# A change to a kernel

A Trainium2 kernel in raw Bass. Each change is traced through the code before it is run; then its result is given, and at the end why.

## The inputs

From the reference program:

~~~python
D_MODEL = 1024
BATCH = 1
SEQ = 1024
DEPTH = 1
HEAD_DIM = 64
N_SB_HEADS = 6
DIL_GROUPS = ((128, 1), (512, 4), (2048, 16))
HG = 2
N_DIL_HEADS = HG * len(DIL_GROUPS)
N_X_HEADS = 4
N_MEM = 256
D_FF = 2816
N_BUCKETS = 32
MAX_DISTANCE = 2048
Q_BLOCK = 128
EPS = 1e-6
N_BRANCH = 3
SB_W = N_SB_HEADS * HEAD_DIM
DIL_W = N_DIL_HEADS * HEAD_DIM
DIL_OUT_W = HG * HEAD_DIM
X_W = N_X_HEADS * HEAD_DIM
IN_COLS = 3 * SB_W + 3 * DIL_W + X_W + N_BRANCH * D_MODEL
kernel_name = "hybrid_gated_stickbreak_dilated_memory_macaron"
_drawn_inputs = setup_inputs
def setup_inputs(seed: int = 0) -> dict:
    key = jax.random.key(seed)
    ks = jax.random.split(key, 24)
    f32 = jnp.float32
    def w(k, shape, fan_in, mult=1.0):
        return jax.random.normal(k, shape, f32) * (mult * fan_in ** -0.5)
    def gain(k, shape):
        return 1.0 + 0.05 * jax.random.normal(k, shape, f32)
    return {
        "x": jax.random.normal(ks[0], (BATCH, SEQ, D_MODEL), f32),
        "mem": jax.random.normal(ks[1], (BATCH, N_MEM, D_MODEL), f32),
        "rel_bias": 0.2 * jax.random.normal(ks[2], (N_BUCKETS, N_DIL_HEADS), f32),
        "ffn1_norm": gain(ks[3], (DEPTH, D_MODEL)),
        "ffn1_w_gu": w(ks[4], (DEPTH, D_MODEL, 2 * D_FF), D_MODEL),
        "ffn1_w_down": w(ks[5], (DEPTH, D_FF, D_MODEL), D_FF),
        "mix_norm": gain(ks[6], (DEPTH, D_MODEL)),
        "mem_norm": gain(ks[7], (DEPTH, D_MODEL)),
        "w_in": w(ks[8], (DEPTH, D_MODEL, IN_COLS), D_MODEL),
        "w_mem_kv": w(ks[9], (DEPTH, D_MODEL, 2 * X_W), D_MODEL),
        "dil_q_gain": gain(ks[10], (DEPTH, HEAD_DIM)),
        "dil_k_gain": gain(ks[11], (DEPTH, HEAD_DIM)),
        "x_q_gain": gain(ks[12], (DEPTH, HEAD_DIM)),
        "x_k_gain": gain(ks[13], (DEPTH, HEAD_DIM)),
        "w_br_sb": w(ks[14], (DEPTH, SB_W, D_MODEL), SB_W),
        "w_br_dil": w(ks[15], (DEPTH, DIL_OUT_W, D_MODEL), DIL_OUT_W),
        "w_br_x": w(ks[16], (DEPTH, X_W, D_MODEL), X_W),
        "w_out": w(ks[17], (DEPTH, D_MODEL, D_MODEL), D_MODEL),
        "ffn2_norm": gain(ks[18], (DEPTH, D_MODEL)),
        "ffn2_w_gu": w(ks[19], (DEPTH, D_MODEL, 2 * D_FF), D_MODEL),
        "ffn2_w_down": w(ks[20], (DEPTH, D_FF, D_MODEL), D_FF),
    }
def setup_inputs(seed=0):
    import zlib
    import numpy as np
    out = dict(_drawn_inputs(seed))
    spreads = {}
    factors = {'rel_bias': 26.037,
     'ffn1_norm': 2.728,
     'mem_norm': 8.0,
     'dil_q_gain': 8.0,
     'dil_k_gain': 8.0,
     'x_q_gain': 8.0,
     'x_k_gain': 8.0,
     'ffn2_norm': 3.089}
    for name, (base, spread) in spreads.items():
        noise = np.random.default_rng([zlib.crc32(name.encode()), seed]).standard_normal(out[name].shape)
        drawn = base * np.exp(spread * noise) if base else spread * noise
        out[name] = jnp.asarray(drawn.astype(out[name].dtype))
    for name, factor in factors.items():
        out[name] = (out[name] * factor).astype(out[name].dtype)
    return out
~~~

## The kernel

This version passes the check below. Parts that the changes do not touch are left out, as marked.

~~~python
from contextlib import ExitStack
import numpy as np
import concourse.bass as bass
from concourse import mybir
P = 128
D = 1024
S = 1024
DT = D // P
FF = 2816
FT = FF // P
MEM = 256
MB = MEM // P
HD = 64
HS, HDL, HX = 6, 6, 4
NG = 3
EPS = 1e-6
NEG = -1e30
GT = 2
NGRP = FT // GT
NRAW, NW = 2, 3
AHEAD = 2
# ... lines 22 to 27 left out
U_DIL = U_QX + 2
U_MERGE = U_DIL + 9
U_OUT = U_MERGE + 4 * DT
U_FFN2 = U_OUT + DT
# ... lines 32 to 41 stand in the diff
ACT = mybir.ActivationFunctionType
AX = mybir.AxisListType
PROJ = [("norm", MEM), ("norm", MEM), ("turn", MEM), ("turn", MEM)]
PROJ += [("copy", S), ("copy", S), ("turn", S)] * 3
PROJ += [("norm", S)] * 2 + [("norm", S)] * 6 + [("turn", S)] * 3
PR_SB, PR_QX, PR_DIL = 4, 13, 15
PR_BESIDE = PR_SB + 3
def count_before(kinds, n):
    return sum(k in kinds for k, _ in PROJ[:n])
# ... lines 51 to 63 left out
def beside_products(s):
    for n, start in SB_BESIDE.items():
# ... lines 66 to 72 stand in the diff
    ctx = ExitStack()
    with ctx:
        base = -(-nc.sbuf_base // 64) * 64
        def at(name, off, shape, dt=F32):
            return nc.alloc_sbuf_tensor_at(name, shape, dt, offset=base + off)
        def sem(name):
            return ctx.enter_context(nc.semaphore(name))
        K = 1024
        XT = 0
# ... lines 82 to 84 left out
        MISC = WL + 4 * K * NW
        AR = MISC + 7936
# ... lines 87 to 93 left out
        ident, _, _, ones, head_ones, causal, neg_mask = (cst[:, i, :] for i in range(7))
        mkT = at("mkT", MISC + 3584, [P, 2, MEM])
# ... lines 96 to 115 stand in the diff
        glu = at("glu", AR + 40 * K, [P, 2, S])
        sq = at("sq", AR + 56 * K, [P, 2, S])
        acc = at("acc", AR + 64 * K, [P, S])
        rB = at("rB", AR + 68 * K, [P, S])
# ... lines 120 to 122 left out
        o_dil = at("o_dil", AR + 12 * K, [P, S])
# ... lines 124 to 132 left out
        sum_lo = at("sum_lo", AR + 20 * K, [P, S], F32R)
        tri_ones = at("tri_ones", MISC + 512, [P, 2, P], F32R)
        sb_a = at("sb_a", XT + 24 * K, [P, 2, S])
# ... lines 136 to 144 stand in the diff
        oM_hi = at("oM_hi", XT, [P, BR, S], F32R)
        oM_lo = at("oM_lo", AR + 24 * K, [P, BR, S], F32R)
        gate = at("gate", AR + 48 * K, [P, 3, S])
        merged = at("merged", AR, [P, 6, S])
        merged2 = at("merged2", XT + 24 * K, [P, 2, S])
        x_back = at("x_back", AR + 24 * K, [P, DT, S])
# ... lines 151 to 157 stand in the diff
        consts_ready = sem("consts_ready")
# ... lines 159 to 165 stand in the diff
        sq_done, acc_done, ss_done = sem("sq_done"), sem("acc_done"), sem("ss_done")
        ln_done, rstd_done, newton = sem("ln_done"), sem("rstd_done"), sem("newton")
        h_hi_done, h_ready = sem("h_hi_done"), sem("h_ready")
        gate_scaled, up_scaled, silu_done = sem("gate_scaled"), sem("up_scaled"), sem("silu_done")
        glu_done, a_hi_done, a_ready = sem("glu_done"), sem("a_hi_done"), sem("a_ready")
        down_done, down_added = sem("down_done"), sem("down_added")
        pr_copied, pr_sq_done = sem("pr_copied"), sem("pr_sq_done")
        pr_aux, pr_ln, pr_rstd, pr_newton, pr_final = (sem(f"pr_{n}") for n in ("aux", "ln", "rstd", "newton", "final"))
        x_kept, x_back_in = sem("x_kept"), sem("x_back_in")
        sb_z, sb_abs, sb_exp, sb_ln = sem("sb_z"), sem("sb_abs"), sem("sb_exp"), sem("sb_ln")
        sb_soft, sb_sp_ready, sb_sum_ready = sem("sb_soft"), sem("sb_sp_ready"), sem("sb_sum_ready")
# ... lines 177 to 184 stand in the diff
        o_hi_done, o_split = sem("o_hi_done"), sem("o_split")
        mg_scaled, gate_done, gated, gated_sum = sem("mg_scaled"), sem("gate_done"), sem("gated"), sem("gated_sum")
        br_done = sem("br_done")
        mg_hi_done, mg_split = sem("mg_hi_done"), sem("mg_split")
        x_added = sem("x_added")
        y_turned, y_ready, y_out = sem("y_turned"), sem("y_ready"), sem("y_out")
        def after(eng, s, value):
            if not isinstance(value, int) or value > 0:
                eng.wait_ge(s, value)
        def at_turn(k, i, step=BODY):
            return k if i is None else step * i + k
        def o_tile(i):
            return o_sb[:, i, :] if i < 3 else o_dil[:, :] if i == 3 else o_x[:, i - 4, :]
        def merged_tile(m):
            return merged[:, m, :] if m < 6 else merged2[:, m - 6, :]
        def v_dil(g):
            return d_v[:, g] if g < 2 else d_v2
# ... lines 202 to 216 left out
        def sum_count(s):
            head, i = divmod(s, 8)
            return head * 13 + (1 + 2 * i if i < 7 else 13)
        def sums_before(s):
# ... lines 221 to 234 stand in the diff
            sp.dma_start(rel[0:32, :], rel_bias).then_inc(rel_in, 16)
            sp.dma_start(oh[:], onehot).then_inc(onehot_in, 16)
            sp.dma_start(m_nat[:], mem.rearrange("(b p) d -> p b d", p=P)).then_inc(mem_in, 16)
            sp.dma_start(cst[:], consts).then_inc(cst_in, 16)
            sp.dma_start(hg_raw[:], head_gains).then_inc(hgain_in, 16)
# ... lines 240 to 255 left out
        def _(pool):
# ... lines 257 to 264 left out
            for s in range(48):
# ... lines 266 to 277 left out
                nc.gpsimd.tensor_copy(sb_sum[:, a:b], sb_l[:, s % 2, a:b]).then_inc(sb_sum_ready, 1)
# ... lines 279 to 284 stand in the diff
            def split_hi(k, i=None):
                if i is None and k >= UNITS:
                    return
                act.wait_ge(raw_in[k % NRAW], 16 * (at_turn(k // NRAW, i, BODY // NRAW) + 1))
                after(act, unit_done, at_turn(k, i) - NW + 1)
                nc.scalar.activation(w_hi[:, k % NW].rearrange("p a b -> p (a b)"), raw[:, k % NRAW, :],
                                     ACT.Copy).then_inc(hi_done, 1)
# ... lines 292 to 322 left out
            def proj_square(n):
                kind, w = PROJ[n]
# ... lines 325 to 329 left out
            def proj_rstd(n):
                kind, w = PROJ[n]
# ... lines 332 to 354 left out
            act.wait_ge(consts_ready, 2)
            nc.scalar.activation(m_rs[:], m_ss[:], ACT.Ln, bias=eps_d[:, 0:1]).then_inc(m_rs_done, 1)
            act.wait_ge(m_rs_done, 1)
            nc.scalar.activation(m_rs[:], m_rs[:], ACT.Exp, scale=-0.5).then_inc(m_rs_done, 1)
            split_hi(0)
            split_hi(1)
# ... lines 361 to 370 stand in the diff
                for k in (2 * n, 2 * n + 1):
                    act.wait_ge(xT_done, k + 1)
                    gain_hi(k, 0)
                proj_rstd(n)
# ... lines 375 to 380 stand in the diff
                act.wait_ge(down_added, DT * (NGRP - 1) + k + 1)
                gain_hi(k, 1)
                square(1, k)
            split_hi(U_FFN1 + FFN_UNITS - 1 + AHEAD)
            act.wait_ge(h_ready, 16)
            act.wait_ge(sq_done, 16)
# ... lines 387 to 400 stand in the diff
                if s >= 2:
# ... lines 402 to 405 left out
                nc.scalar.activation(sb_l[:, s % 2, a:], sb_l[:, s % 2, a:], ACT.Exp, scale=-1.0).then_inc(sb_exp, 1)
# ... lines 407 to 427 left out
            def x_exp(n):
                act.wait_ge(xa_sub, n + 1)
# ... lines 430 to 437 stand in the diff
                    proj_square(p - 1)
                if 0 < n < 9:
                    split_hi(proj_unit(p) + AHEAD)
                if n < 8:
                    for b in range(MB):
                        act.wait_ge(xa_turned, 2 * n + b + 1)
                        after(act, xa_pv, n)
                        nc.scalar.activation(x_pT[:, b, :], ps[:, 1, 512 * b:512 * b + 512], ACT.Copy).then_inc(xa_pT, 1)
                if n:
# ... lines 447 to 473 stand in the diff
            act.wait_ge(unit_done, U_MERGE + 4 * DT - 1)
            for m in range(DT):
# ... lines 476 to 478 left out
                nc.scalar.activation(h_hi[:, m, :], merged_tile(m), ACT.Copy).then_inc(mg_hi_done, 1)
# ... lines 480 to 493 left out
            for m in range(DT):
# ... lines 495 to 505 stand in the diff
                if i is None and k >= UNITS:
# ... lines 507 to 560 left out
            def ffn(f, u0, finish=None):
                t0, g0, u1 = FT * f, NGRP * f, u0 + 2 * GT
# ... lines 563 to 573 left out
            def proj_copy(n):
                kind, w = PROJ[n]
                pr_sq, pr_rs, pr_vT = pr_mem if n < PR_SB else pr_x
                dve.wait_ge(unit_done, proj_unit(n) + 1)
                src = ps[:, proj_pair(n), 0:w]
# ... lines 579 to 585 stand in the diff
                                                   op0=ALU.mult, op1=ALU.mult).then_inc(pr_copied, 1)
                else:
                    nc.vector.tensor_tensor(to, src, rB[:], ALU.mult).then_inc(pr_copied, 1)
            def proj_final(n):
                kind, w = PROJ[n]
                pr_sq, pr_rs, pr_vT = pr_mem if n < PR_SB else pr_x
                i, a = count_before(("norm",), n), aux_before(n)
                src = ps[:, aux_pair(n), 0:w]
# ... lines 594 to 607 left out
            def projections(n0, n1):
# ... lines 609 to 612 left out
                    proj_copy(n)
# ... lines 614 to 624 stand in the diff
            dve.wait_ge(gains_ready, 5)
# ... lines 626 to 636 stand in the diff
                                        g32[:, 3, k:k + 1], None, ALU.mult).then_inc(mT_done, 1)
            split_lo(0)
            split_lo(1)
            for k in range(DT):
# ... lines 641 to 649 stand in the diff
                    dve.wait_ge(x_turned, k + 1)
                    nc.vector.tensor_copy(xT[:, k, :], ps[:, k % 2, :]).then_inc(xT_done, 1)
                split_lo(n + AHEAD)
                for k in (2 * n, 2 * n + 1):
# ... lines 654 to 660 stand in the diff
            def x_subtract(n):
# ... lines 662 to 664 left out
                nc.vector.tensor_reduce(x_max[:], z, AX.X, ALU.max).then_inc(xa_max, 1)
# ... lines 666 to 723 left out
            for n in range(10):
# ... lines 725 to 735 left out
                if 0 < n < 9:
                    split_lo(proj_unit(p) + AHEAD)
                if n + 1 < 8:
# ... lines 739 to 788 stand in the diff
                        after(dve, gated_sum, 2 * (m - 1) + b)
                    else:
                        after(dve, gated, 3 * (m - 1) + 1)
                    nc.vector.tensor_tensor(gate[:, b, :], ps[:, b, :], rB[:], ALU.mult).then_inc(mg_scaled, 1)
# ... lines 793 to 796 left out
                for b in range(3):
                    pair = (3, 0, 1)[b]
# ... lines 799 to 803 left out
                    to = merged_tile(m) if b == 0 else gate[:, b, :]
# ... lines 805 to 823 left out
        def _(pe):
            def mm(o, a, b, start, stop):
                return pe.matmul(o, a, b, start=start, stop=stop, skip_group_check=True)
            def product(pair, slot, hi, lo, width, tiles=DT, w0=0, there=None, k0=0, k1=None):
                halves = [(c, min(c + 512, width)) for c in range(0, width, 512)]
                for k in range(k0, tiles if k1 is None else k1):
                    if there:
                        there(k)
                    first, final = k == 0, k == tiles - 1
                    for c, d in halves:
                        mm(ps[:, pair, c:d], w_hi[:, slot, w0 + k, :], hi(k)[:, c:d], first, False)
                        mm(ps[:, pair, c:d], w_hi[:, slot, w0 + k, :], lo(k)[:, c:d], False, False)
                    for c, d in halves:
                        last = mm(ps[:, pair, c:d], w_lo[:, slot, w0 + k, :], hi(k)[:, c:d], False, final)
                return last
            def hh(k):
                return h_hi[:, k, :]
            def hl(k):
# ... lines 842 to 849 left out
            def down(g, k, slot, i=None, finish=None):
                pe.wait_ge(split_done, at_turn(k, i) + GT)
                pe.wait_ge(a_ready, at_turn(GT * g, i, 2 * GT) + GT)
                for m in range(DT):
                    pair = 2 + m % 2
# ... lines 855 to 869 left out
            def ffn(f, u0, r, finish=None):
                t0, g0, u1 = FT * f, NGRP * f, u0 + 2 * GT
# ... lines 872 to 892 left out
            def proj(n, hi, lo, there=None, k0=0, k1=DT):
                kind, w = PROJ[n]
# ... lines 895 to 905 left out
            def proj_aux(n):
                kind, w = PROJ[n]
                pr_sq, pr_rs, pr_vT = pr_mem if n < PR_SB else pr_x
                i, a, to = count_before(("norm",), n), aux_before(n), aux_pair(n)
# ... lines 910 to 924 left out
            def projections(n0, n1, hi, lo, there=None):
                for n in range(n0, n1):
                    proj(n, hi, lo, there if n == n0 else None)
                    if n == n0:
                        norm_sum(1)
# ... lines 930 to 945 stand in the diff
                for b in range(MB):
                    last = pe.transpose(ps[:, k // 4, (k % 4) * MEM + b * P:(k % 4) * MEM + (b + 1) * P],
                                        m_nat[:, b, k * P:(k + 1) * P], ident)
# ... lines 949 to 959 stand in the diff
                for k in (2 * n, 2 * n + 1):
# ... lines 961 to 969 left out
            def sb_scores(s):
                head, j = s // 8, 7 - s % 8
# ... lines 972 to 991 left out
            def sb_values(s):
                head, j = s // 8, 7 - s % 8
# ... lines 994 to 1042 left out
            def x_values(n):
                h = n // 2
                r = (h % 2) * HD
                for mb in range(MB):
                    pe.wait_ge(xa_pT, 2 * n + mb + 1)
# ... lines 1048 to 1065 stand in the diff
                if n:
                    proj(PR_DIL + n, hh, hl, k1=DT // 2)
# ... lines 1068 to 1074 left out
                if n < 8:
                    x_values(n)
# ... lines 1077 to 1117 stand in the diff
                        pe.wait_ge(mg_scaled, 3 * m)
                    product(b, (u + b) % NW, hh, hl, S).then_inc(unit_done, 1)
                pe.wait_ge(split_done, u + 4)
                if m == 0:
                    pe.wait_ge(o_split, BR)
# ... lines 1123 to 1137 left out
            def y_turn(m):
# ... lines 1139 to 1143 left out
                for b in range(8):
                    last = pe.transpose(ps[:, m % 2, b * P:(b + 1) * P], xT[:, m, b * P:(b + 1) * P], ident)
                last.then_inc(y_turned, 1)
# ... lines 1147 to 1163 stand in the diff
        return dist
    f = np.float32
# ... lines 1166 to 1178 stand in the diff
    tiles = [i == j, -1.0 * (i >= j), -one, one, i // HD == j // HD, i < j, NEG * (i >= j)]
    return np.ascontiguousarray(np.stack([np.asarray(t, np.float32) for t in tiles], axis=1))
# ... lines 1181 to 1202 left out
def kernel(**inputs):
# ... lines 1204 to 1207 left out
    arrays = {
# ... lines 1209 to 1213 left out
        "head_gains": np.stack([np.tile(a[n][0], 2) for n in ("dil_q_gain", "dil_k_gain", "x_q_gain", "x_k_gain")], axis=1),
# ... lines 1215 to 1225 left out
~~~

## The check

Each version is built for the chip and then run in the instruction-level simulator with its race detector on. The run must end, and the outputs must be finite and agree with the reference within bounds. A version can fail by a data race, a semaphore race, a deadlock, NaN or inf, wrong values, a read of memory that it has not written, or a refusal by the build. The simulator fills memory that was never written with NaN and refuses most reads of bytes that still belong to an earlier tile.

## Change 1, to the kernel above

~~~diff
--- before.py
+++ after.py
@@ -32,10 +32,13 @@
 UNITS = U_FFN2 + FFN_UNITS
 BR = (HS * HD + 2 * HD + HX * HD) // P
 BR_OF = ((0, 3), (3, 4), (4, 6))
-STRIP = 15 * P
-G2_AT, G0_AT, G1_AT = 0, 8 * P, 10 * P
 DIL = ((128, 1), (512, 4), (2048, 16))
-TOE = 1152
+RES, NAT = 3 * P, 2 * P
+DN = 32
+TOE = 1408
+TOE_KINDS = ((2, 0, 8, 256, 0), (1, 0, 8, 256, 256), (1, -4, 8, 256, 512), (1, 4, 8, 256, 768), (0, 128, 1, 384, 1024))
+BIAS_AT = ((0, 0, P), (1, P, P), (2, 2 * P, P), (0, 3 * P, P), (3, 4 * P, P), (1, 5 * P, P), (4, 6 * P, 2 * P))
+BIAS_W = 8 * P
 F32 = mybir.dt.float32
 F32R = mybir.dt.float32r
 ALU = mybir.AluOpType
@@ -66,7 +69,6 @@
         if 0 <= s - start < len(K_TILES) - 1:
             return n, K_TILES[s - start], K_TILES[s - start + 1]
     return None
-TOE_PAIR = (2, 3, 0, 1)
 def bank_pieces(lo, hi):
     return [(a, b) for a, b in ((lo, min(hi, 512)), (max(lo, 512), hi)) if a < b]
 def layer(nc, x, mem, weights, gains, head_gains, rel_bias, consts, onehot, out):
@@ -96,20 +98,20 @@
         mv = at("mv", MISC + 3584 + 2048, [P, MB, MEM])
         sm = MISC + 3584 + 4096
         g32 = at("g32", sm, [P, 4, DT])
-        small = at("small", sm + 128, [P, 26])
+        small = at("small", sm + 128, [P, 22])
         hg, m_ss, m_rs, x_max, x_den, x_rden = (small[:, i:i + w] for i, w in ((0, 4), (4, MB), (6, MB), (8, 4), (12, 4), (16, 4)))
-        eps_d, eps_h, b_max, b_nmax, b_den, b_rden = (small[:, i:i + 1] for i in range(20, 26))
+        eps_d, eps_h = (small[:, i:i + 1] for i in range(20, 22))
         x_nat = at("x_nat", HH, [P, DT, 8, P])
         g_raw = at("g_raw", AR + 50 * K, [P, 4, DT])
         hg_raw = at("hg_raw", AR + 50 * K + 128, [P, 4])
         m_nat = at("m_nat", HL, [P, MB, D])
         m_sq = at("m_sq", HL + 8 * K, [P, D])
         mT = at("mT", HL + 12 * K, [P, DT, MEM])
-        oh = at("oh", AR + 32 * K, [33, NG * TOE])
+        oh = at("oh", AR + 32 * K, [33, TOE])
         mT_hi = at("mT_hi", AR, [P, DT, MEM], F32R)
         mT_lo = at("mT_lo", AR + 8 * K, [P, DT, MEM], F32R)
         rel = at("rel", AR + 16 * K, [33, 6])
-        toe = at("toe", AR + 17 * K, [2, NG * TOE])
+        toe = at("toe", AR + 17 * K, [2, TOE])
         a_hi = at("a_hi", AR, [P, 2 * GT, S], F32R)
         a_lo = at("a_lo", AR + 16 * K, [P, 2 * GT, S], F32R)
         silu = at("silu", AR + 32 * K, [P, 2, S])
@@ -136,9 +138,19 @@
         d_qk = at("d_qk", XT, [P, 6, S])
         d_v = at("d_v", XT + 24 * K, [P, 2, 8, P])
         d_v2 = at("d_v2", AR + 32 * K, [P, 8, P])
-        bias = at("bias", AR + 36 * K, [P, 2, STRIP])
-        d_p = at("d_p", AR + 52 * K, [P, 2, STRIP])
-        d_pT = at("d_pT", AR + 24 * K, [P, 3, 512])
+        bias = at("bias", AR + 36 * K, [P, 2, BIAS_W])
+        d_p = at("d_p", AR + 52 * K, [P, 3, RES])
+        d_pT = at("d_pT", AR + 24 * K, [P, 3, RES])
+        d_st = at("d_st", AR + 57 * K, [P, 2, 2, 2, 8])
+        d_st0 = at("d_st0", AR + 57 * K + 256, [P, 2, 2, 8])
+        d_low = at("d_low", AR + 57 * K + 384, [P, 2, 8])
+        d_w = at("d_w", AR + 57 * K + 448, [P, 2, 2, 8])
+        d_den = at("d_den", AR + 57 * K + 576, [P, 2, 2, 8])
+        d_tot = at("d_tot", AR + 57 * K + 704, [P, 2, 8])
+        d_rtot = at("d_rtot", AR + 57 * K + 768, [P, 2, 8])
+        d_f = at("d_f", AR + 57 * K + 832, [P, 2, 2, 8])
+        d_fB = at("d_fB", AR + 60 * K, [P, 2, S])
+        d_o0 = at("d_o0", AR + 52 * K, [P, S])
         x_q = at("x_q", AR + 48 * K, [P, 2, S])
         x_p = at("x_p", AR + 24 * K, [P, 4, MEM])
         x_pT = at("x_pT", AR + 28 * K, [P, MB, 512])
@@ -151,7 +163,10 @@
         y_nat = at("y_nat", HH, [P, 8, D])
         ps = ctx.enter_context(nc.psum_tensor("ps", [P, 4, 1024], F32))
         x_keep = nc.dram_tensor("x_keep", (P, DT * S), F32, kind="Internal").ap()
-        toe_keep = nc.dram_tensor("toe_keep", (2, P, NG * TOE), F32, kind="Internal").ap()
+        toe_row = nc.dram_tensor("toe_row", (2, TOE), F32, kind="Internal").ap()
+        toe_keep = nc.dram_tensor("toe_keep", (2, P, TOE), F32, kind="Internal").ap()
+        d_st_keep = nc.dram_tensor("d_st_keep", (2, 2, S), F32, kind="Internal").ap()
+        d_f_keep = nc.dram_tensor("d_f_keep", (2, 2, S), F32, kind="Internal").ap()
         x_in = [sem(f"x_in{i}") for i in range(8)]
         mem_in, cst_in, gain_in, hgain_in = sem("mem_in"), sem("cst_in"), sem("gain_in"), sem("hgain_in")
         onehot_in, rel_in = sem("onehot_in"), sem("rel_in")
@@ -159,7 +174,8 @@
         gains_ready = sem("gains_ready")
         raw_in = [sem(f"raw_in{i}") for i in range(NRAW)]
         hi_done, split_done, unit_done = sem("hi_done"), sem("split_done"), sem("unit_done")
-        toe_done, toe_kept, toe_out, bias_in = sem("toe_done"), sem("toe_kept"), sem("toe_out"), [sem("bias_in0"), sem("bias_in1")]
+        toe_done, toe_kept, toe_out, toe_spread = sem("toe_done"), sem("toe_kept"), sem("toe_out"), sem("toe_spread")
+        bias_in = [sem("bias_in0"), sem("bias_in1")]
         m_ss_done, m_rs_done, m_scaled = sem("m_ss_done"), sem("m_rs_done"), sem("m_scaled")
         m_turned, mT_done, mT_hi_done, mT_split = sem("m_turned"), sem("mT_done"), sem("mT_hi_done"), sem("mT_split")
         x_turned, xT_done = sem("x_turned"), sem("xT_done")
@@ -177,8 +193,11 @@
         tri_ready, sb_sum_hi, sb_sum_split, sb_sp_hi, sb_sp_split = (
             sem(n) for n in ("tri_ready", "sb_sum_hi", "sb_sum_split", "sb_sp_hi", "sb_sp_split"))
         sb_cum, sb_a_ready, sb_av, sb_o = sem("sb_cum"), sem("sb_a_ready"), sem("sb_av"), sem("sb_o")
-        d_z, d_biased, d_negmax, d_exp, d_rden, d_prob = (sem(f"d_{n}") for n in ("z", "biased", "negmax", "exp", "rden", "prob"))
-        d_turned, d_pT_ready, d_pv, d_o, d_gap = (sem(f"d_{n}") for n in ("turned", "pT_ready", "pv", "o", "gap"))
+        d_z, d_biased, d_exp, d_turned, d_pT_ready, d_pv, d_o = (
+            sem(f"d_{n}") for n in ("z", "biased", "exp", "turned", "pT_ready", "pv", "o"))
+        d_st_out, d_st_in, d_f_out, d_f_in = (sem(f"d_{n}") for n in ("st_out", "st_in", "f_out", "f_in"))
+        d_lowest, d_gaps, d_weighed, d_dens, d_total, d_inverse, d_factor, d_mixed = (
+            sem(f"d_{n}") for n in ("lowest", "gaps", "weighed", "dens", "total", "inverse", "factor", "mixed"))
         xa_z, xa_max, xa_sub, xa_exp, xa_sum, xa_rden, xa_prob = (
             sem(f"xa_{n}") for n in ("z", "max", "sub", "exp", "sum", "rden", "prob"))
         xa_turned, xa_pT, xa_pv, xa_o = (sem(f"xa_{n}") for n in ("turned", "pT", "pv", "o"))
@@ -221,14 +240,25 @@
             return s - -(-s // 8)
         def bank(i):
             return ps[:, i // 2, (i % 2) * 512:(i % 2) * 512 + 512]
-        def ps_flat(lo, hi):
-            return ps[:, 0:2, :].rearrange("p a b -> p (a b)")[:, lo:hi]
-        chunks = []
-        for n in range(16):
-            blocks = dilated_plan(n % 8)[1]
-            chunks += [(n, blocks[c:c + 4], c == 0, c + 4 >= len(blocks)) for c in range(0, len(blocks), 4)]
-        def chunks_before(n):
-            return sum(c[0] < n for c in chunks)
+        def by_residue(a):
+            return a.rearrange("q (p e r) -> q r e p", e=2, r=4)
+        def from_residue(a):
+            return a.rearrange("q (r e p) -> q p e r", r=4, e=2)
+        def in_slots(a):
+            return a.rearrange("q (r e p) -> q r e p", r=4, e=2)
+        def is_residue(n):
+            return n >= PR_DIL and (n - PR_DIL) % 3 > 0
+        def d_width(n):
+            i = n % 16
+            return RES if i < 8 else NAT if i > 8 else P
+        def d_bias(n):
+            i = n % 16
+            a = i % 2 * RES if i < 8 else BIAS_W - d_width(n)
+            return bias[:, n // 16, a:a + d_width(n)]
+        def d_stat(kind, n):
+            head, i = divmod(n, 16)
+            c = i % 2 * 4 + i // 2 if i < 8 else i - 8
+            return d_st[:, kind, i // 8, head, c:c + 1]
         block = ctx.enter_context(nc.Block())
         @block.sync
         def _(sp):
@@ -279,6 +309,19 @@
                 if j < 7:
                     nc.gpsimd.tensor_tensor(sb_sum[:, b:], sb_sum[:, b:], sb_l[:, s % 2, b:],
                                             ALU.add).then_inc(sb_sum_ready, 1)
+            pool.wait_ge(d_exp, DN)
+            for kind in range(2):
+                for hh in range(2):
+                    pool.dma_start(d_st_keep[kind, hh].rearrange("(b p) -> p b", p=P), d_st[:, kind, 1, hh, :],
+                                   allow_slow_non_contiguous=True).then_inc(d_st_out, 16)
+            pool.wait_ge(d_st_out, 64)
+            pool.dma_start(d_st0[:], d_st_keep.rearrange("k h (p c) -> p k h c", c=8)).then_inc(d_st_in, 16)
+            pool.wait_ge(d_factor, 2)
+            pool.dma_start(d_f_keep.rearrange("g h (p c) -> p g h c", c=8), d_f[:]).then_inc(d_f_out, 16)
+            pool.wait_ge(d_f_out, 16)
+            for hh in range(2):
+                pool.dma_start(d_fB[hh * HD:(hh + 1) * HD, :, :],
+                               d_f_keep[:, hh, :].unsqueeze(0).to_broadcast([HD, 2, S])).then_inc(d_f_in, 16)
             square_sums(2)
         @block.scalar
         def _(act):
@@ -361,10 +404,8 @@
             for k in range(DT):
                 act.wait_ge(mT_done, k + 1)
                 nc.scalar.activation(mT_hi[:, k, :], mT[:, k, :], ACT.Copy).then_inc(mT_hi_done, 1)
-            act.wait_ge(toe_kept, NG + 1)
-            for hh in range(2):
-                act.dma_start(toe_keep[hh:hh + 1, :, :], toe[hh:hh + 1, :].unsqueeze(1).to_broadcast([1, P, NG * TOE])
-                              ).then_inc(toe_out, 16)
+            act.wait_ge(toe_kept, 2)
+            act.dma_start(toe_row[:, :], toe[:, :]).then_inc(toe_out, 16)
             for n in range(PR_SB):
                 proj_square(n)
                 split_hi(n + AHEAD)
@@ -375,6 +416,9 @@
                 for k in (2 * n, 2 * n + 1):
                     square(0, k)
             rstd(0)
+            act.wait_ge(toe_out, 16)
+            for hh in range(2):
+                act.dma_start(toe_keep[hh], toe_row[hh:hh + 1, :].to_broadcast([P, TOE])).then_inc(toe_spread, 16)
             ffn(0, U_FFN1)
             act.preload_act_table_set("natural_log_exp_and_others")
             for k in range(DT):
@@ -387,14 +431,14 @@
             act.dma_start(x_keep[:, :], xT[:, :, :].rearrange("p k s -> p (k s)")).then_inc(x_kept, 16)
             rstd(1)
             def load_bias(hh):
-                for g, c, w, x0 in dilated_windows():
-                    src = bass.AP(toe_keep.tensor, (hh * P * NG + g) * TOE + x0, [[NG * TOE - 1, P], [1, w]])
+                for kind, c, w in BIAS_AT:
+                    src = bass.AP(toe_keep.tensor, hh * P * TOE + TOE_KINDS[kind][4] + P - 1, [[TOE - 1, P], [1, w]])
                     act.dma_start(bias[:, hh, c:c + w], src).then_inc(bias_in[hh], 16)
-            def d_evacuate(c):
-                w = len(chunks[c][1]) * P
-                act.wait_ge(d_turned, c + 1)
-                after(act, d_pv, c - 2)
-                nc.scalar.activation(d_pT[:, c % 3, 0:w], bank(4 + c % 3)[:, 0:w], ACT.Copy).then_inc(d_pT_ready, 1)
+            def d_evacuate(n):
+                w = d_width(n)
+                act.wait_ge(d_turned, n + 1)
+                after(act, d_pv, n - 2)
+                nc.scalar.activation(d_pT[:, n % 3, 0:w], bank(2 + n % 2)[:, 0:w], ACT.Copy).then_inc(d_pT_ready, 1)
             def sb_explog(s):
                 a = (7 - s % 8) * P
                 act.wait_ge(sb_z, s + 1)
@@ -430,8 +474,9 @@
                 nc.scalar.activation(x_p[:], x_p[:], ACT.Exp).then_inc(xa_exp, 1)
             x_exp(0)
             act.wait_ge(sb_o, 6)
-            act.wait_ge(toe_out, 32)
+            act.wait_ge(toe_spread, 32)
             load_bias(0)
+            load_bias(1)
             for n in range(10):
                 p = PR_DIL + n
                 if n:
@@ -447,27 +492,27 @@
                     proj_rstd(p - 1)
                 if n + 1 < 8:
                     x_exp(n + 1)
-            act.wait_ge(xa_o, 8)
-            load_bias(1)
-            at_chunk = 0
-            for n in range(16):
-                segs, blocks = dilated_plan(n % 8)
-                lo, hi = segs[0][0], segs[-1][1]
-                act.wait_ge(d_negmax, n + 1)
-                after(act, d_rden, n)
-                nc.scalar.activation(d_p[:, n % 2, lo:hi], d_p[:, n % 2, lo:hi], ACT.Exp, bias=b_nmax[:, 0:1],
-                                     accum_out=b_den[:, 0:1]).then_inc(d_exp, 1)
-                for c in range(chunks_before(n - 1), chunks_before(n)) if n else ():
-                    d_evacuate(c)
-            for c in range(chunks_before(15), len(chunks)):
-                d_evacuate(c)
-            act.wait_ge(d_o, 4)
-            for i in range(BR):
+            for n in range(DN):
+                w = d_width(n)
+                act.wait_ge(d_biased, n + 1)
+                nc.scalar.activation(d_p[:, n % 3, 0:w], d_p[:, n % 3, 0:w], ACT.Exp, bias=d_stat(0, n), scale=-1.0,
+                                     accum_out=d_stat(1, n)).then_inc(d_exp, 1)
+                if n:
+                    d_evacuate(n - 1)
+            d_evacuate(DN - 1)
+            act.wait_ge(d_gaps, 2)
+            nc.scalar.activation(d_w[:].rearrange("p g h c -> p (g h c)"), d_w[:].rearrange("p g h c -> p (g h c)"),
+                                 ACT.Exp).then_inc(d_weighed, 1)
+            split_hi(U_MERGE + AHEAD)
+            for i in (0, 1, 2, 4, 5, 3):
+                if i == 3:
+                    act.wait_ge(d_o, 1)
                 nc.scalar.activation(oM_hi[:, i, :], o_tile(i), ACT.Copy).then_inc(o_hi_done, 1)
             for m in range(DT):
                 u = U_MERGE + 4 * m
                 for b in range(3):
-                    split_hi(u + b + AHEAD)
+                    if m or b:
+                        split_hi(u + b + AHEAD)
                     act.wait_ge(mg_scaled, 3 * m + b + 1)
                     nc.scalar.activation(gate[:, b, :], gate[:, b, :], ACT.Sigmoid).then_inc(gate_done, 1)
                 split_hi(u + 3 + AHEAD)
@@ -495,11 +540,6 @@
                 act.wait_ge(y_turned, m + 1)
                 nc.scalar.activation(y_nat[:, :, m * P:(m + 1) * P], ps[:, m % 2, :].rearrange("p (b c) -> p b c", c=P),
                                      ACT.Copy).then_inc(y_ready, 1)
-        def d_out(dve, n):
-            hh, b = divmod(n, 8)
-            dve.wait_ge(d_pv, chunks_before(n + 1))
-            nc.vector.tensor_copy(o_dil[hh * HD:hh * HD + HD, (b - 3) * P:(b + 1) * P],
-                                  bank(7)[hh * HD:hh * HD + HD, :]).then_inc(d_o, 1)
         @block.vector
         def _(dve):
             def split_lo(k, i=None):
@@ -579,7 +619,9 @@
                 if kind == "turn":
                     after(dve, pr_aux, aux_before(n))
                 to = pr_vT[:, 0:w] if kind == "turn" else proj_dest(n)
-                if n < PR_SB:
+                if is_residue(n):
+                    nc.vector.tensor_tensor(in_slots(to), by_residue(src), by_residue(rB[:]), ALU.mult).then_inc(pr_copied, 1)
+                elif n < PR_SB:
                     nc.vector.tensor_copy(to, src).then_inc(pr_copied, 1)
                 elif kind == "copy" and (n - PR_SB) % 3 == 0:
                     nc.vector.scalar_tensor_tensor(out=to, in0=src, scalar=HD ** -0.5, in1=rB[:],
@@ -614,11 +656,13 @@
                 proj_final(n1 - 1)
             nc.vector.memset(eps_d[:], D * EPS).then_inc(consts_ready, 1)
             nc.vector.memset(eps_h[:], HD * EPS).then_inc(consts_ready, 1)
-            nc.vector.memset(rel[32:33, :], NEG).then_inc(consts_ready, 1)
+            nc.vector.memset(rel[32:33, :], -NEG).then_inc(consts_ready, 1)
+            dve.wait_ge(rel_in, 16)
+            nc.vector.tensor_scalar(rel[0:32, :], rel[0:32, :], -1.0, None, ALU.mult).then_inc(consts_ready, 1)
             dve.wait_ge(gain_in, 16)
             nc.vector.tensor_scalar(g32[:], g_raw[:], float(D) ** 0.5, None, ALU.mult).then_inc(gains_ready, 1)
             dve.wait_ge(hgain_in, 16)
-            nc.vector.tensor_scalar(hg[:, 0:1], hg_raw[:, 0:1], 1.0, None, ALU.mult).then_inc(gains_ready, 1)
+            nc.vector.tensor_scalar(hg[:, 0:1], hg_raw[:, 0:1], -1.0, None, ALU.mult).then_inc(gains_ready, 1)
             nc.vector.tensor_scalar(hg[:, 1:2], hg_raw[:, 1:2], 8.0, None, ALU.mult).then_inc(gains_ready, 1)
             nc.vector.tensor_scalar(hg[:, 2:3], hg_raw[:, 2:3], 1.0, None, ALU.mult).then_inc(gains_ready, 1)
             nc.vector.tensor_scalar(hg[:, 3:4], hg_raw[:, 3:4], 8.0, None, ALU.mult).then_inc(gains_ready, 1)
@@ -626,11 +670,9 @@
             dve.wait_ge(m_rs_done, 2)
             for b in range(MB):
                 nc.vector.tensor_scalar(m_nat[:, b, :], m_nat[:, b, :], m_rs[:, b:b + 1], None, ALU.mult).then_inc(m_scaled, 1)
-            def keep_toe(q):
-                dve.wait_ge(toe_done, q + 1)
-                nc.vector.tensor_copy(toe[:, q * TOE:q * TOE + 1024], ps[0:2, TOE_PAIR[q], :]).then_inc(toe_kept, 1)
-            keep_toe(0)
-            keep_toe(1)
+            dve.wait_ge(toe_done, 1)
+            nc.vector.tensor_copy(toe[:, 0:1024], ps[0:2, 2, :]).then_inc(toe_kept, 1)
+            nc.vector.tensor_copy(toe[:, 1024:TOE], ps[0:2, 3, 0:TOE - 1024]).then_inc(toe_kept, 1)
             for k in range(DT):
                 dve.wait_ge(m_turned, k // 4 + 1)
                 nc.vector.tensor_scalar(mT[:, k, :], ps[:, k // 4, (k % 4) * MEM:(k % 4 + 1) * MEM],
@@ -641,9 +683,6 @@
                 dve.wait_ge(mT_hi_done, k + 1)
                 nc.vector.tensor_tensor(mT_lo[:, k, :], mT[:, k, :], mT_hi[:, k, :].bitcast(F32),
                                         ALU.subtract).then_inc(mT_split, 1)
-            keep_toe(2)
-            nc.vector.tensor_copy(toe[:, :].rearrange("p (g n) -> p g n", g=NG)[:, :, 1024:TOE],
-                                  ps[0:2, TOE_PAIR[3], 0:NG * P].rearrange("p (g n) -> p g n", g=NG)).then_inc(toe_kept, 1)
             for n in range(PR_SB):
                 proj_copy(n)
                 for k in (2 * n, 2 * n + 1):
@@ -654,7 +693,7 @@
                     gain_lo(0, k, 0)
                 proj_final(n)
             newton_rstd(0)
-            dve.wait_ge(toe_out, 32)
+            dve.wait_ge(toe_out, 16)
             ffn(0, U_FFN1, lambda m: gain_lo(1, m - 1, 1) if m else None)
             gain_lo(1, DT - 1, 1)
             newton_rstd(1)
@@ -739,50 +778,56 @@
                     x_subtract(n + 1)
                 if n:
                     proj_final(p - 1)
-            gap_done = 0
-            for n in range(16):
-                hh, b = divmod(n, 8)
-                segs, blocks = dilated_plan(b)
-                lo, hi = segs[0][0], segs[-1][1]
-                if b == 0:
-                    dve.wait_ge(bias_in[hh], 16 * 7)
+            for n in range(DN):
+                w = d_width(n)
+                if n == 0:
+                    dve.wait_ge(bias_in[0], 16 * len(BIAS_AT))
+                    dve.wait_ge(bias_in[1], 16 * len(BIAS_AT))
                 dve.wait_ge(d_z, n + 1)
-                if n > 1:
-                    dve.wait_ge(d_turned, chunks_before(n - 1))
-                if n:
-                    dve.wait_ge(d_exp, n)
-                if len(segs) == 1:
-                    nc.vector.tensor_tensor_reduce(d_p[:, n % 2, lo:hi], ps_flat(lo, hi), bias[:, hh, lo:hi], 1.0, -3e38,
-                                                   ALU.add, ALU.max, b_max[:, 0:1]).then_inc(d_biased, 1)
-                else:
-                    for c, d in segs:
-                        nc.vector.tensor_tensor(d_p[:, n % 2, c:d], ps_flat(c, d), bias[:, hh, c:d], ALU.add).then_inc(d_gap, 1)
-                    nc.vector.memset(d_p[:, n % 2, segs[0][1]:segs[1][0]], NEG).then_inc(d_gap, 1)
-                    gap_done += 3
-                    dve.wait_ge(d_gap, gap_done)
-                    nc.vector.tensor_reduce(b_max[:, 0:1], d_p[:, n % 2, lo:hi], AX.X, ALU.max).then_inc(d_biased, 1)
-                dve.wait_ge(d_biased, n + 1)
-                nc.vector.tensor_scalar(b_nmax[:], b_max[:], -1.0, None, ALU.mult).then_inc(d_negmax, 1)
-                dve.wait_ge(d_exp, n + 1)
-                after(dve, d_prob, n)
-                nc.vector.reciprocal(b_rden[:], b_den[:]).then_inc(d_rden, 1)
-                dve.wait_ge(d_rden, n + 1)
-                nc.vector.tensor_scalar(d_p[:, n % 2, lo:hi], d_p[:, n % 2, lo:hi], b_rden[:, 0:1], None,
-                                        ALU.mult).then_inc(d_prob, 1)
-                if n % 4 == 1 and n > 1:
-                    d_out(dve, n - 2)
-            d_out(dve, 15)
+                after(dve, d_turned, n - 2)
+                nc.vector.tensor_tensor_reduce(d_p[:, n % 3, 0:w], ps[:, 0, n % 2 * 512:n % 2 * 512 + w], d_bias(n), 1.0, 3e38,
+                                               ALU.add, ALU.min, d_stat(0, n)).then_inc(d_biased, 1)
+            def d_weigh():
+                low12, low0 = d_st[:, 0, 0], d_st0[:, 0]
+                den12, den0 = d_st[:, 1, 0], d_st0[:, 1]
+                dve.wait_ge(d_st_in, 16)
+                nc.vector.tensor_tensor(d_low[:], low12, low0, ALU.min).then_inc(d_lowest, 1)
+                dve.wait_ge(d_lowest, 1)
+                nc.vector.tensor_tensor(d_w[:, 0], d_low[:], low12, ALU.subtract).then_inc(d_gaps, 1)
+                nc.vector.tensor_tensor(d_w[:, 1], d_low[:], low0, ALU.subtract).then_inc(d_gaps, 1)
+                dve.wait_ge(d_weighed, 1)
+                nc.vector.tensor_tensor(d_den[:, 0], d_w[:, 0], den12, ALU.mult).then_inc(d_dens, 1)
+                nc.vector.tensor_tensor(d_den[:, 1], d_w[:, 1], den0, ALU.mult).then_inc(d_dens, 1)
+                dve.wait_ge(d_dens, 2)
+                nc.vector.tensor_tensor(d_tot[:], d_den[:, 0], d_den[:, 1], ALU.add).then_inc(d_total, 1)
+                dve.wait_ge(d_total, 1)
+                nc.vector.reciprocal(d_rtot[:], d_tot[:]).then_inc(d_inverse, 1)
+                dve.wait_ge(d_inverse, 1)
+                for g in range(2):
+                    nc.vector.tensor_tensor(d_f[:, g], d_w[:, g], d_rtot[:], ALU.mult).then_inc(d_factor, 1)
+            def d_combine():
+                dve.wait_ge(d_pv, DN)
+                dve.wait_ge(d_f_in, 32)
+                nc.vector.tensor_tensor(o_dil[:].rearrange("q (p e r) -> q p e r", e=2, r=4), from_residue(ps[:, 2, :]),
+                                        d_fB[:, 0].rearrange("q (p e r) -> q p e r", e=2, r=4), ALU.mult).then_inc(d_mixed, 1)
+                nc.vector.tensor_tensor(d_o0[:], ps[:, 3, :], d_fB[:, 1], ALU.mult).then_inc(d_mixed, 1)
+                dve.wait_ge(d_mixed, 2)
+                nc.vector.tensor_tensor(o_dil[:], o_dil[:], d_o0[:], ALU.add).then_inc(d_o, 1)
+            d_weigh()
             def merged_lo(m):
                 dve.wait_ge(mg_hi_done, m + 1)
                 nc.vector.tensor_tensor(h_lo[:, m, :], merged_tile(m), h_hi[:, m, :].bitcast(F32),
                                         ALU.subtract).then_inc(mg_split, 1)
-            for i in range(BR):
-                dve.wait_ge(o_hi_done, i + 1)
-                nc.vector.tensor_tensor(oM_lo[:, i, :], o_tile(i), oM_hi[:, i, :].bitcast(F32),
-                                        ALU.subtract).then_inc(o_split, 1)
             for m in range(DT):
                 u = U_MERGE + 4 * m
                 for b in range(3):
+                    if m == 0 and b == 1:
+                        for at_, i in enumerate((0, 1, 2, 4, 5, 3)):
+                            if i == 3:
+                                d_combine()
+                            dve.wait_ge(o_hi_done, at_ + 1)
+                            nc.vector.tensor_tensor(oM_lo[:, i, :], o_tile(i), oM_hi[:, i, :].bitcast(F32),
+                                                    ALU.subtract).then_inc(o_split, 1)
                     split_lo(u + b + AHEAD)
                     dve.wait_ge(unit_done, u + b + 1)
                     if b:
@@ -930,16 +975,11 @@
                     else:
                         proj_aux(n - 1)
                 proj_aux(n1 - 1)
-            def toe_group(g):
-                for c in (0, 512):
-                    last = mm(ps[0:2, TOE_PAIR[g], c:c + 512], rel[:, 2 * g:2 * g + 2],
-                              oh[:, g * TOE + c:g * TOE + c + 512], True, True)
-                last.then_inc(toe_done, 1)
             pe.wait_ge(onehot_in, 16)
-            pe.wait_ge(rel_in, 16)
-            pe.wait_ge(consts_ready, 3)
-            toe_group(0)
-            toe_group(1)
+            pe.wait_ge(consts_ready, 4)
+            for g, _, _, w, c in TOE_KINDS:
+                last = mm(ps[0:2, 2 + c // 1024, c % 1024:c % 1024 + w], rel[:, 2 * g:2 * g + 2], oh[:, c:c + w], True, True)
+            last.then_inc(toe_done, 1)
             pe.wait_ge(cst_in, 16)
             pe.wait_ge(m_scaled, MB)
             for k in range(DT):
@@ -949,11 +989,7 @@
                 if k % 4 == 3:
                     last.then_inc(m_turned, 1)
             pe.wait_ge(mT_done, DT)
-            for g in range(NG):
-                mm(ps[0:2, TOE_PAIR[3], g * P:(g + 1) * P], rel[:, 2 * g:2 * g + 2],
-                   oh[:, g * TOE + 1024:(g + 1) * TOE], True, True)
-            toe_group(2)
-            pe.wait_ge(toe_kept, NG + 1)
+            pe.wait_ge(toe_kept, 2)
             for n in range(PR_SB):
                 proj(n, lambda k: mT_hi[:, k, :], lambda k: mT_lo[:, k, :],
                      there=(lambda k: pe.wait_ge(mT_split, k + 1)) if n == 0 else None)
@@ -1048,18 +1084,18 @@
                     last = mm(bank(2)[r:r + HD, :], mv[:, mb, h * HD:(h + 1) * HD], x_pT[:, mb, :], mb == 0, mb == MB - 1)
                 last.then_inc(xa_pv, 1)
             def d_scores(n):
-                head, b = divmod(n, 8)
+                head, i = divmod(n, 16)
                 r = head * HD
-                after(pe, d_biased, n)
-                q = lambda g: d_qk[r:r + HD, g, b * P:(b + 1) * P]
-                kk = lambda g, c, d: d_qk[r:r + HD, 3 + g, c:d]
-                a = (7 - b) * P
-                for c, d in bank_pieces(a, 1024):
-                    mm(ps_flat(c, d), q(2), kk(2, c - a, d - a), True, True)
-                lo = max(b - 1, 0)
-                mm(ps_flat(G0_AT + (lo - b + 1) * P, G0_AT + 2 * P), q(0), kk(0, lo * P, (b + 1) * P), True, True)
-                for i in range(min(b, 4) + 1):
-                    last = mm(ps_flat(G1_AT + i * P, G1_AT + (i + 1) * P), q(1), kk(1, (b - i) * P, (b - i + 1) * P), True, True)
+                after(pe, d_biased, n - 1)
+                to = bank(n % 2)
+                if i < 8:
+                    own, other = slice(i * P, (i + 1) * P), slice(i // 2 * 2 * P, (i // 2 * 2 + 2) * P)
+                    mm(to[:, 0:P], d_qk[r:r + HD, 2, own], d_qk[r:r + HD, 5, own], True, True)
+                    last = mm(to[:, P:RES], d_qk[r:r + HD, 1, own], d_qk[r:r + HD, 4, other], True, True)
+                else:
+                    b = i - 8
+                    last = mm(to[:, 0:d_width(n)], d_qk[r:r + HD, 0, b * P:(b + 1) * P],
+                              d_qk[r:r + HD, 3, max(b - 1, 0) * P:(b + 1) * P], True, True)
                 last.then_inc(d_z, 1)
             pe.wait_ge(sb_o, 6)
             for n in range(9):
@@ -1077,41 +1113,42 @@
             pe.wait_ge(xa_o, 8)
             pe.wait_ge(pr_final, aux_before(PR_DIL + 6))
             d_scores(0)
+            d_scores(1)
             proj_aux(PR_DIL + 8)
-            def d_turn(c):
-                n, blocks, _, _ = chunks[c]
-                pe.wait_ge(d_prob, n + 1)
-                after(pe, d_pT_ready, c - 2)
-                for i, (at_, _, _) in enumerate(blocks):
-                    last = pe.transpose(bank(4 + c % 3)[:, i * P:(i + 1) * P], d_p[:, n % 2, at_:at_ + P], ident)
+            def d_turn(n):
+                pe.wait_ge(d_exp, n + 1)
+                after(pe, d_pT_ready, n - 1)
+                for i in range(d_width(n) // P):
+                    last = pe.transpose(bank(2 + n % 2)[:, i * P:(i + 1) * P], d_p[:, n % 3, i * P:(i + 1) * P], ident)
                 last.then_inc(d_turned, 1)
-            def d_values(c):
-                n, blocks, begin, end = chunks[c]
-                r = (n // 8) * HD
-                pe.wait_ge(d_pT_ready, c + 1)
-                if begin and n % 4 == 0:
-                    after(pe, d_o, n // 4)
-                for i, (_, g, kb) in enumerate(blocks):
-                    last = mm(bank(7)[r:r + HD, (n % 4) * P:(n % 4 + 1) * P], v_dil(g)[:, kb, r:r + HD],
-                              d_pT[:, c % 3, i * P:(i + 1) * P], begin and i == 0, end and i == len(blocks) - 1)
+            def d_values(n):
+                head, i = divmod(n, 16)
+                r = head * HD
+                pe.wait_ge(d_pT_ready, n + 1)
+                if i < 8:
+                    pair, c, held = 2, i, ((2, i), (1, i // 2 * 2), (1, i // 2 * 2 + 1))
+                else:
+                    pair, c, held = 3, i - 8, [(0, kb) for kb in range(max(i - 9, 0), i - 7)]
+                for j, (g, kb) in enumerate(held):
+                    last = mm(ps[r:r + HD, pair, c * P:(c + 1) * P], v_dil(g)[:, kb, r:r + HD], d_pT[:, n % 3, j * P:(j + 1) * P],
+                              j == 0, j == len(held) - 1)
                 last.then_inc(d_pv, 1)
             pe.wait_ge(pr_final, aux_before(len(PROJ)))
-            for c in range(len(chunks) + 2):
-                if c < len(chunks):
-                    if chunks[c][2] and chunks[c][0] + 1 < 16:
-                        d_scores(chunks[c][0] + 1)
-                    d_turn(c)
-                if c == len(chunks):
-                    pe.wait_ge(d_biased, 16)
-                    pe.wait_ge(split_done, U_MERGE + 1)
-                    product(0, U_MERGE % NW, hh, hl, S).then_inc(unit_done, 1)
-                if c >= 2:
-                    d_values(c - 2)
-            pe.wait_ge(d_o, 4)
+            for n in range(DN):
+                d_turn(n)
+                if n + 2 < DN:
+                    d_scores(n + 2)
+                if n:
+                    d_values(n - 1)
+            d_values(DN - 1)
+            pe.wait_ge(split_done, U_MERGE + 1)
+            product(0, U_MERGE % NW, hh, hl, S).then_inc(unit_done, 1)
             for m in range(DT):
                 u = U_MERGE + 4 * m
                 for b in range(0 if m else 1, 3):
                     pe.wait_ge(split_done, u + b + 1)
+                    if m == 0 and b == 2:
+                        pe.wait_ge(d_o, 1)
                     if m and b < 2:
                         pe.wait_ge(gated, 3 * (m - 1) + b + 2)
                     if m and b == 2:
@@ -1147,17 +1184,6 @@
             ffn(1, U_FFN2, 2, lambda m: y_turn(m - 2) if m > 1 else None)
             y_turn(DT - 2)
             y_turn(DT - 1)
-def dilated_plan(b):
-    g2 = [((7 - b + k) * P, 2, k) for k in range(b + 1)]
-    g0 = [(G0_AT + (k - b + 1) * P, 0, k) for k in range(max(b - 1, 0), b + 1)]
-    g1 = [(G1_AT + i * P, 1, b - i) for i in range(min(b, 4) + 1)]
-    end = G1_AT + (min(b, 4) + 1) * P
-    segs = [((7 - b) * P, end)] if b else [(7 * P, 8 * P), (9 * P, end)]
-    return segs, g2 + g0 + g1
-def dilated_windows():
-    back = TOE - 1 - P
-    return ([(2, G2_AT, 8 * P, back - 7 * P), (0, G0_AT, 2 * P, back - P)]
-            + [(1, G1_AT + i * P, P, back - i * P) for i in range(5)])
 def t5_bucket(dist):
     exact, last, farthest = 16, 31, 2048
     if dist < exact:
@@ -1166,13 +1192,14 @@
     large = exact + int(f(np.log(f(dist) / f(exact))) / f(np.log(farthest / exact)) * f(exact))
     return min(large, last)
 def bias_onehot():
-    t = np.zeros((33, NG, TOE), np.float32)
-    for g, (w, d) in enumerate(DIL):
-        for x in range(TOE):
-            dist = S - 1 - x
+    t = np.zeros((33, TOE), np.float32)
+    for g, zero, step, width, begin in TOE_KINDS:
+        w, d = DIL[g]
+        for y in range(width):
+            dist = zero + step * (P - 1 - y)
             ok = 0 <= dist <= w and dist % d == 0
-            t[t5_bucket(dist) if ok else 32, g, x] = 1.0
-    return t.reshape(33, NG * TOE)
+            t[t5_bucket(dist) if ok else 32, begin + y] = 1.0
+    return t
 def constants():
     i, j = np.arange(P)[:, None], np.arange(P)[None, :]
     one = np.ones((P, P))
~~~

### Trace

1. Hunks in order.
- Constants: `STRIP` goes; `TOE=1408`, `RES=384`, `DN=32`, `BIAS_W=1024`.
- Buffers: `oh`, `toe`, `bias`, `d_p` and `d_pT` resized; `d_st` to `d_f` at AR+57K; `d_fB` at 60K; `d_o0` at 52K; four DRAM tensors.
- Semaphores: `d_st_out`, `d_st_in`, `d_f_out`, `d_f_in`, `toe_spread` and others.
- Pool: four statistics DMAs, a reload, a factor store, two broadcasts.
- ACT: toe path, both bias loads early, 32 exps, `split_hi(U_MERGE+2)` moved up, order (0,1,2,4,5,3).
- DVE: residue copies, negated gain and bias, running minimum, `d_weigh`, `d_combine`.
- PE: one toe group, scores in banks 0-1, transposes in banks 2-3, values in pairs 2-3.
- Host: one-hot by kinds.

2. Toe path. Kinds begin at 0, 256, 512, 768 (pair 2) and 1024 (pair 3, width 384); none crosses a 512-column bank. `consts_ready` gets eps_d, eps_h, the row-32 memset and the negation, so 4. The negation follows `dve.wait_ge(rel_in, 16)`, which also covers PE. `toe_kept` reaches 2, PE waits 2 before the projections. `toe_row` needs `toe_out` 16, the spread follows, and loads wait `toe_spread` 32. DVE and ACT both wait `toe_out` 16 before the FFN overwrites AR+17K.

3. Do the windows carry the right distance? The source starts at begin+127 with partition step TOE-1, so y=127-p+j. Group 2: distance 8(p-j). Group 1 even block: 8(p-j), then -4+8(p-j); odd block: +4, then 0. `BIAS_AT` holds (0,1,2) then (0,3,1), matching block i=2r+e. Natural: 128+p-j over two blocks; i=8 has width 128 and starts at column 896, giving p-j. Largest y: 254 of 256, and 382 of 384. Seven loads per head, and DVE waits 112 on each semaphore.

4. Are q, k and v all permuted? `(n - PR_DIL) % 3 > 0` is true for 1, 2, 4, 5, 7, 8: q, k, v of groups 1 and 2. The copy maps token 8p+4e+r to (2r+e)128+p, with `rB` permuted alike, three free dims each. The body of `proj_square` is left out, so whether it squares the copied tile is not shown; `proj_final` reads the sums at the aux pair. Nothing printed contradicts the permuted order.

5. Signs. `hg[:,0]` is negated and `rel` is negated with +1e30 for the mask. The reduce gives min(-s) = -max. The exp with scale -1 and that bias is exp(s-max). Every row holds distance 0, so no denominator is zero. In `d_weigh`, low-low12 is max12-max, at most 0.

6. Score and probability rings. Bank n%2: `d_scores(n)` waits `d_biased` n-1, which covers n-2's reader; at n=2 that is 1, at n=31 it is 30. `d_p[n%3]`: DVE waits `d_turned` n-2, the count after turn n-3. Bank 2+n%2: `d_turn(n)` waits `d_pT_ready` n-1. `d_pT[n%3]`: ACT waits `d_pv` n-2. All exact. For n=5, turn 5 needs exp 5, whose score was issued in trip 3; ACT evacuates 4 after exp 5, then values 4 run. No cycle, and the last evacuation stands after the loop.

7. First use of PSUM. `d_scores(0)` and `(1)` write pair 0 after `xa_o` 8 and the norm finals. The removed kernel's first block wrote only banks 1 and 2, so bank 0 is written earlier than before. The pair assignment of the last projection is left out; `x_values` uses bank 2, and the old write already took the second half of pair 0. Transposes into bank 2 follow the full `pr_final` wait.

8. Values. Block i<8 accumulates three products, natural blocks one or two, each closed before the next start in its bank. The Trainium skill's PSUM page says a start clears bits over the bank and written quadrants but leaves data, so finished neighbour columns survive. Heads use rows 0-63 and 64-127. V indices match the transposed block order.

9. Statistics round trip. For i<8, c=i%2*4+i//2=4e+r, so slot [p,c] is token 8p+c. Natural sums are stored by `(b p)` and reloaded by `(p c)`, hence the same token. Pool waits `d_exp` 32, then 64 for four DMAs, then 16 per step, then `d_factor` 2; DVE waits `d_f_in` 32. The Trainium skill's DMA page says data has landed only at the full increment; each wait is the full total. d_weigh has a wait between every dependent pair.

10. Space. `d_p` is 4608 bytes, to 56.5K. `d_f` ends at 57K+960. `d_fB` ends at 68K, where `rB` begins. `d_o0` overlays `d_p` after `d_pv` 32. `bias` ends at 44K, 512 bytes beyond the old first-head strip during the cross-attention; `x_q` starts at 48K. Offsets of the projection scratch are left out. DVE starts `d_p` only after its last `proj_final`, which ends that scratch's use.

11. Does early `oM_lo` writing (24K to 48K) hit `d_pT` or `d_v2` while PE reads them? It stands at m=0, b=1, after DVE waited `unit_done` U_MERGE+1. That product is issued after `d_values(31)`, and the PSUM page says matmuls complete in program order. Closed. `oM_hi` over `d_qk`: ACT waits `d_gaps` 2, downstream of `d_exp` 32 and therefore of all scores.

12. `pe.wait_ge(d_biased, 16)` is gone before the merge product in pair 0. `d_turn(31)` waits `d_exp` 32, and that exp waited `d_biased` 32. Pair 1 was drained, since `d_values(31)` waited `d_pT_ready` 32. Pair 2 at b=2 waits `d_o` 1; pair 3 waits `o_split` 6.

13. Could the merge handshake stall? ACT writes tiles 0, 1, 2, 4, 5 and waits `d_o`. DVE passes b=0 because `split_hi(U_MERGE+2)` came earlier, splits five lows, runs `d_combine`, and raises `d_o`. PE's b=1 needs only split U_MERGE+1, made in the projection loop. ACT then copies tile 3, runs the b=0 sigmoid and goes on with `split_hi(U_MERGE+3)`. `gate[:,1]` over `d_o0` and `gate[:,2]` over `d_f` come after `d_combine`. No cycle.

14. The riskiest access is the `oM_lo` write over `d_pT`, closed by the `unit_done` wait in b=0. Remaining doubt sits in left-out offsets, `proj_square`, and builder acceptance of the four-dimensional patterns and the min reduce. The forecast is that it passes.

Verdict before the run: it passes the check (chance of passing: 81 in 100).

### Result

The version passed the check. It also gave the right result on a Trainium2 chip.

## Why change 1 passed

A near version was refused by the build:

~~~text
ValueError: Your last dimension for d_st_keep ap.ap=[[1, 128], [128, 8]] isn't contiguous! This results in O(n) DMAs for 1 element each. Fix or silence with `dma_start(..., allow_slow_non_contiguous=True)` or `with nc.allow_non_contiguous_dma(reason=...)`, which add [1, 1] padding
  line 1249, in kernel: layer(nc, *args, out)
  line 285, in layer: @block.gpsimd
  line 315, in _: pool.dma_start(d_st_keep[kind, hh].rearrange("(b p) -> p b", p=P), d_st[:, kind, 1, hh, :]).then_inc(d_st_out, 16)
~~~

From that version to this one:

~~~diff
--- before.py
+++ after.py
@@ -313,5 +313,6 @@
             for kind in range(2):
                 for hh in range(2):
-                    pool.dma_start(d_st_keep[kind, hh].rearrange("(b p) -> p b", p=P), d_st[:, kind, 1, hh, :]).then_inc(d_st_out, 16)
+                    pool.dma_start(d_st_keep[kind, hh].rearrange("(b p) -> p b", p=P), d_st[:, kind, 1, hh, :],
+                                   allow_slow_non_contiguous=True).then_inc(d_st_out, 16)
             pool.wait_ge(d_st_out, 64)
             pool.dma_start(d_st0[:], d_st_keep.rearrange("k h (p c) -> p k h c", c=8)).then_inc(d_st_in, 16)
~~~

The place where the build could most easily have refused this version is the store of the natural-block statistics. `d_st_keep[kind, hh].rearrange("(b p) -> p b", p=P)` steps one element per partition and 128 elements per block. The last dimension is therefore not contiguous, and each of the four DMAs moves 1024 single elements.

The message prints this pattern as `[[1, 128], [128, 8]]` and names the `pool.dma_start` into `d_st_keep`. The two versions differ only in `allow_slow_non_contiguous=True` on that call. By the message, the argument silences the check and adds `[1, 1]` padding, a last dimension of one element, which leaves the addresses and the number of elements as they were. The rule comes from the message; the Trainium skill's DMA page gives the cost, one descriptor per element for such a last dimension. The reload by `(p c)` and the store of `d_f` end in a run of 8 adjacent elements.

The round trip is also ordered. Pool waits `d_exp` 32 before the stores and `d_st_out` 64 before the reload. DVE waits `d_st_in` 16 before `d_weigh` and `d_f_in` 32 before `d_combine`. The `oM_lo` writes over `d_pT` stand behind DVE's wait for `unit_done`, and the merge product is issued after `d_values(DN - 1)`. Removing any of these waits was not run.

The trace in hindsight. The forecast was right, and steps 6, 9, 11 and 13 close the ordering hazards. Step 9 has one false detail: "then 64 for four DMAs, then 16 per step, then `d_factor` 2". After 64, Pool waits `d_factor` 2 and then `d_f_out` 16; the reload's `d_st_in` 16 is waited on by DVE.

Step 9 followed the addresses of the `(b p)` store but did not test its last step of 128 against the builder, where the near version failed. Step 14 doubted builder acceptance of the four-dimensional patterns and the min reduce, not of this store, and the result settles that doubt. Steps 4, 7 and 10 rested partly on left-out lines (`proj_square`, the projection pairs, the scratch offsets). The pass supports them without showing those lines.

To carry over. When a change adds a DMA that transposes a small statistic through DRAM, write out both access patterns as step and count. If the last step is not 1, look for `allow_slow_non_contiguous=True` on that call or `with nc.allow_non_contiguous_dma(reason=...)` around it; whatever the step, check the full-count wait before the reload.
